# A change to a kernel

A Trainium2 kernel in Tile. Each change is traced through the code before it is run; then its result is given, and at the end why.

## The inputs

From the reference program:

~~~python
D_MODEL = 1024
BATCH = 1
SEQ = 2048
DEPTH = 1
DEC_BATCH = 8
DEC_SEQ = 8
PAST_LEN = 2048
PAGE_SIZE = 128
HEAD_DIM = 64
MIX_WIDTH = D_MODEL
A_W = MIX_WIDTH // 2
B_W = MIX_WIDTH - A_W
H_ATTN = A_W // HEAD_DIM
H_RWKV = B_W // HEAD_DIM
BRANCHES = ((128, 1), (512, 4), (2048, 16))
MAX_WINDOW = 2048
MAX_DIL = 16
Q_BLOCK = 128
NUM_BUCKETS = 32
MAX_DISTANCE = 2048
LORA_W = 64
LORA_A = 64
LORA_G = 160
N_SHIFT = 3 * B_W + LORA_W + LORA_A + LORA_G
N_IN = 3 * A_W + N_SHIFT
D_FF = 4 * D_MODEL
RMS_EPS = 1e-6
GN_EPS = 64e-5
NEG_INF = -1e30
kernel_name = 'hybrid_dilated_attn_rwkv7_step'
f32 = jnp.float32
_drawn_inputs = setup_inputs
def setup_inputs(seed: int = 0) -> dict:
    key = jax.random.key(seed)
    ks = jax.random.split(key, 32)
    L = DEPTH
    lw = min(MAX_WINDOW, PAST_LEN)
    nrm = lambda kk, shape, s: jax.random.normal(kk, shape, f32) * s
    return {
        'x_prompt': nrm(ks[0], (BATCH, SEQ, D_MODEL), 1.0),
        'x_sample': nrm(ks[1], (DEC_BATCH, DEC_SEQ, D_MODEL), 1.0),
        'cache_k_win': nrm(ks[2], (L, DEC_BATCH, lw, H_ATTN, HEAD_DIM), 1.0),
        'cache_v_win': nrm(ks[3], (L, DEC_BATCH, lw, H_ATTN, HEAD_DIM), 1.0),
        'state_wkv': nrm(ks[4], (L, DEC_BATCH, H_RWKV, HEAD_DIM, HEAD_DIM), 0.3),
        'state_shift': nrm(ks[5], (L, DEC_BATCH, N_SHIFT), 1.0),
        'bias_table': nrm(ks[6], (NUM_BUCKETS, H_ATTN), 0.5),
        'ln1_g': 1.0 + nrm(ks[7], (L, D_MODEL), 0.02),
        'w_in': nrm(ks[8], (L, D_MODEL, N_IN), D_MODEL ** -0.5),
        'q_norm_g': 1.0 + nrm(ks[9], (L, HEAD_DIM), 0.02),
        'k_norm_g': 1.0 + nrm(ks[10], (L, HEAD_DIM), 0.02),
        'mu_shift': jax.random.uniform(ks[11], (L, N_SHIFT), f32),
        'w0': jax.random.uniform(ks[12], (L, B_W), f32, -6.0, 1.0),
        'w_lora2': nrm(ks[13], (L, LORA_W, B_W), 0.1),
        'a0': nrm(ks[14], (L, B_W), 0.5),
        'a_lora2': nrm(ks[15], (L, LORA_A, B_W), 0.1),
        'g_lora2': nrm(ks[16], (L, LORA_G, B_W), LORA_G ** -0.5),
        'k_k': 0.85 + nrm(ks[17], (L, B_W), 0.05),
        'k_a': 1.0 + nrm(ks[18], (L, B_W), 0.05),
        'r_k': nrm(ks[19], (L, H_RWKV, HEAD_DIM), 0.1),
        'lnx_g': 1.0 + nrm(ks[20], (L, B_W), 0.02),
        'lnx_b': nrm(ks[21], (L, B_W), 0.02),
        'w_out': nrm(ks[22], (L, D_MODEL, D_MODEL), D_MODEL ** -0.5),
        'ln2_g': 1.0 + nrm(ks[23], (L, D_MODEL), 0.02),
        'w_mlp1': nrm(ks[24], (L, D_MODEL, D_FF), D_MODEL ** -0.5),
        'w_mlp2': nrm(ks[25], (L, D_FF, D_MODEL), D_FF ** -0.5),
    }
def setup_inputs(seed=0):
    import zlib
    import numpy as np
    out = dict(_drawn_inputs(seed))
    spreads = {}
    factors = {'q_norm_g': 154.715,
     'lnx_g': 21.77,
     'lnx_b': 23.059,
     'ln2_g': 9.632,
     'bias_table': 7.164,
     'r_k': 5.125}
    for name, (base, spread) in spreads.items():
        noise = np.random.default_rng([zlib.crc32(name.encode()), seed]).standard_normal(out[name].shape)
        drawn = base * np.exp(spread * noise) if base else spread * noise
        out[name] = __import__('jax').numpy.asarray(drawn.astype(out[name].dtype))
    for name, factor in factors.items():
        out[name] = (out[name] * factor).astype(out[name].dtype)
    return out
~~~

## The kernel

This version passes the check below. Parts that the changes do not touch are left out, as marked.

~~~python
from contextlib import ExitStack
import math
import numpy as np
import concourse.bass as bass
import concourse.tile as tile
from concourse import mybir
F32 = mybir.dt.float32
F32R = mybir.dt.float32r
AF = mybir.ActivationFunctionType
ALU = mybir.AluOpType
AX = mybir.AxisListType
PSUM = bass.MemoryType.PSUM
DRAM = bass.MemoryType.DRAM
P = 128
D = 1024
KT = D // P
T = 2048
NS = 64
NG = 4
GT = 512
UT = 256
C = 32
DECAY = math.exp(-0.5)
NEG = -1e30
def bc(ap, axis, n):
    a = ap.unsqueeze(axis)
    shape = list(a.shape)
    shape[axis] = n
    return a.broadcast_to(shape)
def host_inputs(inp):
# ... lines 31 to 47 left out
    def fm(a, n):
        z = np.zeros(n * P, np.float32)
        z[:a.size] = np.asarray(a).ravel()
        return f(z.reshape(n, P).T)
# ... lines 52 to 55 left out
    out["qkg"] = f(np.stack([np.tile(inp["q_norm_g"][0], 2), np.tile(inp["k_norm_g"][0], 2)], 1))
# ... lines 57 to 76 left out
    for ty in range(2):
# ... lines 78 to 83 left out
        for ty in range(2):
# ... lines 85 to 98 left out
def _bucket(dist):
    dist = np.maximum(dist, 0)
    large = 16 + (np.log(np.maximum(dist, 1) / 16) / math.log(2048 / 16) * 16).astype(np.int32)
    return np.where(dist < 16, dist, np.minimum(large, 31)).astype(np.int32)
BRANCH = ((128, 1), (512, 4), (2048, 16))
def _onehot():
    z = np.zeros((33, 3, 384), np.float32)
    for b, (w, d) in enumerate(BRANCH):
        for x in range(384):
            j = 255 - x
            if 0 <= j <= 128:
                z[_bucket(np.array(j * d)), b, x] = 1
            else:
                z[32, b, x] = NEG
    return z
def _sample_onehot():
    z = np.zeros((33, 3 * 528 + 1544), np.float32)
    def put(col, dist, d):
        j = dist // d
        if dist % d == 0 and 0 <= j <= 128:
            z[_bucket(np.array(dist)), col] = 1
        else:
            z[32, col] = NEG
# ... lines 122 to 127 left out
OUTS = {
# ... lines 129 to 137 left out
def build(tc, I, O, dbg=None, upto=9):
    nc = tc.nc
    ctx = ExitStack()
    with ctx:
        _build(ctx, tc, nc, I, O, dbg or {}, upto)
def _build(ctx, tc, nc, I, O, dbg, upto):
    V, S, PE, G = nc.vector, nc.scalar, nc.tensor, nc.gpsimd
    def stt(out, in0, scalar, in1, op0, op1):
        V.scalar_tensor_tensor(out=out, in0=in0, scalar=scalar, in1=in1, op0=op0, op1=op1)
    def tsc(out, in0, s1, s2, op0, op1):
        V.tensor_scalar(out, in0, s1, s2, op0, op1)
    def tt(out, a, b, op):
        V.tensor_tensor(out, a, b, op)
    def act(out, in_, func, bias=0.0, scale=1.0, **kw):
        S.activation(out, in_, func, bias=bias, scale=scale, **kw)
    def pool(**kw):
        if kw.get("space") is not DRAM:
            kw["reuse_waits"] = "tile"
        return tc.tile_pool(**kw)
# ... lines 157 to 159 left out
    ident = const.tile([P, P], F32, name="ident")
    ones = const.tile([P, P], F32, name="ones")
    G.memset(ones, 1.0)
    mhalf = const.tile([P, 32], F32, name="mhalf")
# ... lines 164 to 166 left out
    ln1 = c1.tile([P, KT], F32, name="ln1")
    def cload(name, shape=None, eng=nc.sync):
        t = c1.tile(list(I[name].shape) if shape is None else shape, F32, name="c_" + name)
        eng.dma_start(out=t, in_=I[name])
        return t
    qhD = dram.tile([4, P, T], F32, name="qhD")
    qlD = dram.tile([4, P, T], F32, name="qlD")
    khD = dram.tile([4, P, T], F32, name="khD")
    klD = dram.tile([4, P, T], F32, name="klD")
    vD = dram.tile([T, 512], F32, name="vD")
    vSD = dram.tile([NS, 512], F32, name="vSD")
    qSD = dram.tile([4, P, NS], F32, name="qSD")
    kSD = dram.tile([4, P, NS], F32, name="kSD")
    xsD = dram.tile([15, P, T + NS], F32, name="xsD")
    mixA = dram.tile([4, P, T + NS], F32, name="mixA")
    mixR = dram.tile([4, P, T + NS], F32, name="mixR")
    rw = ph1.enter_context(pool(name="rw", bufs=1))
    rw2 = ph1.enter_context(pool(name="rw2", bufs=2))
    rw3 = ph1.enter_context(pool(name="rw3", bufs=2))
    drw = ph1.enter_context(pool(name="drw", bufs=2, space=DRAM))
# ... lines 187 to 192 left out
    NZ = 3
    ND = 4
    zt = [rw.tile([P, 2, 4, 64], F32, name=f"z{i}") for i in range(NZ)]
    for z in zt:
        G.memset(z, 0.0)
    dt_ = [rw.tile([P, 2, 4, 64], F32, name=f"d{i}") for i in range(ND)]
    tz_ = [rw.tile([P, 2, 4, 4, C], F32, name=f"tz{i}") for i in range(2)]
    for z in tz_:
        G.memset(z, 0.0)
    def ms():
        return pms.tile([P, 512], F32, name="ms", tag="ms")
    def cs_():
        return pch.tile([P, 512], F32, name="cs", tag="cs")
    def pj():
        return ppj.tile([P, 512], F32, name="pj", tag="pj")
    def split(src, hi, lo):
        act(hi, src, AF.Copy)
        tt(lo, src, hi.bitcast(F32), ALU.subtract)
    def norm1(g):
        n = GT + NS if g == 0 else GT
        ntile = 5 if g == 0 else 4
        ssq2 = rw2.tile([P, 2, 5], F32, name="ssq")
        V.memset(ssq2, 1.0)
        ssq = ssq2
        if g == 0:
            xb = nt.tile([P, KT, GT + NS], F32, name="xb", tag="nl").rearrange("p k t -> p (k t)")
        for i in range(ntile):
# ... lines 220 to 226 left out
            for hf in range(2):
                xt = wp.tile([P, 512], F32, name="xt", tag="qn", bufs=3)
# ... lines 229 to 236 left out
        rst = rw2.tile([P, 5], F32, name="rst")
        G.tensor_tensor(rst, ssq, mhalf[:, 0:5], ALU.pow)
        rb = [pj(), pj()] if g == 0 else [pj()]
        for i in range(ntile):
            m = P if i < 4 else NS
            dg = rw2.tile([P, P], F32, name="dg")
            tsc(dg[:m, :m], ident[:m, :m], rst[:m, i:i + 1], None, ALU.mult, ALU.bypass)
            PE.matmul(rb[i // 4][:, (i % 4) * P:(i % 4) * P + m], ones[:m], dg[:m, :m], start=True, stop=True)
        nh = nt.tile([P, KT, GT + NS], F32R, name="nh")
        nl = nt.tile([P, KT, GT + NS], F32R, name="nl")
        for k in range(KT):
            xg = wp.tile([P, GT + NS], F32, name="xg", tag="xg", bufs=3)
# ... lines 249 to 254 left out
    def wpanel(src, m):
        sh = list(src.shape)
        wr = wp.tile(sh, F32, name="wr", tag="wr")
        nc.sync.dma_start(out=wr, in_=src)
        wh = wp.tile(sh, F32R, name="wh", tag="wh", bufs=5)
        wl = wp.tile(sh, F32R, name="wl", tag="wl", bufs=5)
        split(wr[:, :, :m], wh[:, :, :m], wl[:, :, :m])
        return wh, wl
    def rproj(g, j, nh, nl):
# ... lines 264 to 274 left out
        dst = wp.tile([P, GT + NS], F32, name="xst", tag="xg", bufs=3)
        for ps, (c0, n) in zip(pss_, chunks):
# ... lines 277 to 291 left out
    def lora_prep(xl, n):
        th = rw.tile([P, UT], F32, name="th", tag="t0")
        act(th[0:64, :n], xl[0:64, :n], AF.Tanh)
        sw = rw.tile([P, UT], F32R, name="sw")
        act(sw[0:64, :n], th[0:64, :n], AF.Copy)
        tt(sw[64:128, :n], th[0:64, :n], sw[0:64, :n].bitcast(F32), ALU.subtract)
        sa = rw.tile([P, UT], F32R, name="sa")
        act(sa[64:128, :n], xl[64:128, :n], AF.Copy)
        tt(sa[0:64, :n], xl[64:128, :n], sa[64:128, :n].bitcast(F32), ALU.subtract)
        return sw, sa
    def gate_prep(gt, x1, x2, n):
        sgh = rw.tile([P, UT], F32R, name="sgh", tag="t1")
        sgl = rw.tile([P, UT], F32R, name="sgl", tag="t2")
        sgt = rw.tile([96, UT], F32R, name="sgt", tag="t3")
        t = rw.tile([P, UT], F32, name="gt", tag="t0")
# ... lines 307 to 309 left out
        t2 = rw.tile([P, UT], F32, name="gt2", tag="t0")
# ... lines 311 to 323 left out
    def prep(st, p, n, r, k, v, sample):
        nch = n // C
        L1, BK, GC, qP, b1, gt, vsc = st["L1"], st["BK"], st["GC"], st["qP"], st["b1"], st["gt"], st["vsc"]
        sw, sa = st["lora"]
        c3 = lambda ap: ap.rearrange("p (c t) -> p c t", t=C)
# ... lines 329 to 332 left out
        t0 = rw.tile([P, UT], F32, name="t0", tag="t0")
# ... lines 334 to 338 left out
        Gm = rw.tile([P, 8, C + 1], F32, name="Gm", tag="Gm")
        G.memset(Gm[:, :nch, 0:1], 1.0)
        act(Gm[:, :nch, 1:], c3(t0[:, :n]), AF.Exp, scale=-DECAY)
        t1 = rw.tile([P, UT], F32, name="t1", tag="t1")
# ... lines 343 to 347 left out
        t2 = rw.tile([P, UT], F32, name="t2", tag="t2")
        act(t2[:, :n], za[:, :n], AF.Tanh, bias=a0h[:, p:p + 1], scale=0.5)
        t3 = rw.tile([P, UT], F32, name="t3", tag="t3")
        act(t3[:, :n], t2[:, :n], AF.Identity, bias=oka[:, p:p + 1], scale=hka[:, p:p + 1])
        tt(t3[:, :n], t3[:, :n], k, ALU.mult)
        tt(BK[:, p, :nch, C:], c3(t3[:, :n]), c3(t1[:, :n]), ALU.mult)
        stt(t1[:, :n], k, hkk[:, p:p + 1], t1[:, :n], ALU.mult, ALU.mult)
        stt(BK[:, p, :nch, :C], c3(t2[:, :n]), 1.0, c3(t1[:, :n]), ALU.add, ALU.mult)
        for ty, rr in ((0, slice(0, 64)), (1, slice(64, 128))):
            stt(L1[rr, ty, p, :nch, :C], c3(k)[rr], nkk[rr, p:p + 1], Gm[rr, :nch, :C], ALU.mult, ALU.mult)
            tt(L1[rr, ty, p, :nch, C:], c3(r)[rr], Gm[rr, :nch, 1:], ALU.mult)
        act(t2[:, :n], k, AF.Square, scale=kkv[:, p:p + 1])
        ssp = ms()
        for c in range(nch):
            PE.matmul(ssp[32 * p:32 * p + 32, c:c + nch + 1:nch], t2[:, c * C:(c + 1) * C], sel2, start=True, stop=True, tile_position=(0, 32 * p))
        tsc(qP[32 * p:32 * p + 32, :2 * nch], ssp[32 * p:32 * p + 32, :2 * nch], 1e-24, None, ALU.max, ALU.bypass)
# ... lines 364 to 376 left out
        vs = rw.tile([P, 2, P], F32, name="vs", bufs=2)
        act(vs[:, :n // P, :].rearrange("p i f -> p (i f)"), vt[:, :n], AF.Copy)
        nc.sync.dma_start(out=vsc[0:n].rearrange("(i q) f -> q i f", q=P)[:, :, ps_], in_=vs[:, :n // P, :])
    bvD = dram.tile([8, P, 3, 384], F32, name="bvD")
    NSV = 3 * 528 + 1544
    svD = dram.tile([8, 8, NSV], F32, name="svD")
    def bias_vectors():
        btab = c1.tile([33, 8], F32, name="btab")
        nc.sync.dma_start(out=btab, in_=I["btab"])
        bv1 = dram.tile([8, 3, 384], F32, name="bv1")
        def by_distance(src, n):
            oh = wp.tile([P, 512], F32, name="oh", tag="qn", bufs=3)
            nc.sync.dma_start(out=oh[:33, :n], in_=src)
            ps = pj()
            PE.matmul(ps[:8, :n], btab, oh[:33, :n], start=True, stop=True)
            sb = wp.tile([P, 512], F32, name="sb", tag="qn", bufs=3)
            act(sb[:8, :n], ps[:8, :n], AF.Copy)
            return sb
# ... lines 395 to 403 left out
    def new_unit():
        return dict(
            L1=rw2.tile([P, 2, 4, 8, 64], F32, name="L1"),
            BK=rw2.tile([P, 4, 8, 64], F32, name="BK"),
            GC=rw2.tile([P, 4, 8], F32, name="GC"),
            qP=rw2.tile([P, 16], F32, name="qP"),
            b1=rw2.tile([P, 4, UT], F32, name="b1"),
            gt=rw2.tile([P, 4, UT], F32, name="gt"),
            vsc=drw.tile([UT, 512], F32, name="vsc"),
        )
    def core(st, n, sample, g, fill):
        nch = n // C
        L1, BK, GC, qP, b1, gt, vsc = st["L1"], st["BK"], st["GC"], st["qP"], st["b1"], st["gt"], st["vsc"]
        np_ = 8 * nch
        V.reciprocal(qP[:, :2 * nch], qP[:, :2 * nch])
        qt = ms()
        PE.transpose(qt[:2 * nch, :P], qP[:, :2 * nch], ident)
        qts = rw2.tile([16, P], F32, name="qts")
        act(qts[:2 * nch], qt[:2 * nch, :P], AF.Copy)
        qd = drw.tile([16, P], F32, name="qd")
        nc.sync.dma_start(out=qd[:2 * nch], in_=qts[:2 * nch])
        qv = rw2.tile([P, C], F32, name="qv")
        nc.sync.dma_start(out=qv[:np_], in_=qd[:2 * nch].rearrange("a (p s) -> (a p) s", s=C))
        mtd = drw.tile([2, nch, 4, C, C], F32, name=f"mtd{nch}")
        for p in range(4):
            for h in range(nch // 8):
                ps = ms()
                for c in range(8):
                    cc = h * 8 + c
                    o = slice(c * 64, (c + 1) * 64)
                    PE.matmul(ps[64:128, o], BK[0:64, p, cc, :], L1[0:64, 0, p, cc, :], start=True, stop=True, tile_position=(0, 64))
                    PE.matmul(ps[0:64, o], BK[64:128, p, cc, :], L1[64:128, 1, p, cc, :], start=True, stop=True, tile_position=(64, 0))
                cs = slice(h * 8, h * 8 + 8)
                for ty, rr in ((0, slice(64, 128)), (1, slice(0, 64))):
                    tt(L1[rr, ty, p, cs, :], ps[rr, :].rearrange("p (c t) -> p c t", t=64), bc(cmask[rr], 1, 8), ALU.mult)
                fill(1)
            for ty, r0 in ((0, 64), (1, 0)):
                nc.sync.dma_start(out=mtd[ty, :, p].rearrange("c s t -> s c t"), in_=L1[r0:r0 + C, ty, p, :nch, :C])
        mt = rw.tile([P, C, C], F32, name="mt", tag="mt")
        nc.sync.dma_start(out=mt[:np_], in_=mtd.rearrange("y c p s t -> (y c p) s t"))
        for ty, r0 in ((0, 64), (1, 0)):
            G.memset(L1[r0:r0 + C, ty, :, :nch, :C], 0.0)
        def dprep(c, ci):
            tp = cs_()
            tpv = tp.rearrange("p (a f) -> p a f", a=4)
            for p in range(4):
                PE.transpose(tpv[:, p, :], BK[:, p, c:c + 2, :].rearrange("p c t -> p (c t)"), ident)
            de, do = dt_[ci % ND], dt_[(ci + 1) % ND]
            act(de[64:128, 0], tpv[0:64, :, 0:64], AF.Copy)
            act(de[0:64, 1], tpv[0:64, :, 64:128], AF.Copy)
            act(do[64:128, 0], tpv[64:128, :, 0:64], AF.Copy)
            act(do[0:64, 1], tpv[64:128, :, 64:128], AF.Copy)
        def vload(c, ci):
            z = zt[ci % NZ]
            vv = vsc[c * C:(c + 1) * C].rearrange("t (p f) -> t p f", p=4)
            nc.sync.dma_start(out=z[96:128, 0], in_=vv[:, :, 0:64])
            nc.sync.dma_start(out=z[32:64, 1], in_=vv[:, :, 64:128])
            if sample:
                nc.sync.dma_start(out=z[0:64, 0], in_=I["wkv0"][0:64, c])
                nc.sync.dma_start(out=z[64:128, 1], in_=I["wkv0"][64:128, c])
        ci0 = core.count
# ... lines 465 to 469 left out
        xt = mt
        tmp = rw.tile([P, 256], F32, name="itmp")
        L = 8 if sample else C
        for s in range(1, L - 1):
# ... lines 474 to 476 left out
            tt(xt[:np_, 0:s, s + 1:L], xt[:np_, 0:s, s + 1:L], tv, ALU.add)
            fill(1)
        V.memset(xt[:np_].rearrange("p a b -> p (a b)")[:, 0:C * C:C + 1], 1.0)
        xtd = drw.tile([2, nch, 4, C, C], F32, name=f"xtd{nch}")
        nc.sync.dma_start(out=xtd.rearrange("y c p s t -> (y c p) s t"), in_=xt[:np_])
        def tload(c, ci):
            tz = tz_[(ci // 4) % 2]
            for p in range(4):
                for ty in range(2):
                    nc.sync.dma_start(out=tz[32 * p:32 * p + 32, ty, p], in_=xtd[ty, c:c + 4, p].rearrange("c s t -> s c t"))
        tload(0, ci0)
        fill(7)
        def norm(c, yps):
            y8 = yps.rearrange("p c t f -> p (c t) f")
            mean = rw2.tile([P, 8], F32, name="mean")
            V.tensor_reduce(mean, y8, AX.X, ALU.add)
            tsc(mean, mean, 1.0 / 64, None, ALU.mult, ALU.bypass)
            yc = rw.tile([P, 8, 64], F32, name="yc", tag="w", bufs=3)
            tt(yc, y8, bc(mean, 2, 64), ALU.subtract)
            yield
            ysq = rw.tile([P, 8, 64], F32, name="ysq", tag="w", bufs=3)
            act(ysq, yc, AF.Square)
            yield
            var = rw2.tile([P, 8], F32, name="var")
            V.tensor_reduce(var, ysq, AX.X, ALU.add)
            tsc(var, var, 1.0 / 64, 64e-5, ALU.mult, ALU.add)
            rs = rw2.tile([P, 8], F32, name="rs")
            G.tensor_tensor(rs, var, mhalf[:, 0:8], ALU.pow)
            yield
            yield
            tt(yc, yc, bc(rs, 2, 64), ALU.mult)
            yield
            yt = cs_()
            ytv = yt.rearrange("p (h c t) -> p c h t", h=4, c=4)
            for i in range(4):
                PE.transpose(ytv[:, i], yc[:, 2 * i:2 * i + 2, :].rearrange("p a f -> p (a f)"), ident)
            mo = rw.tile([P, 4, P], F32, name="mo", tag="w", bufs=3)
            yield
            if sample:
                cs = slice((c - 3) * 8, (c + 1) * 8)
                for p in range(4):
                    y3 = yt[:, p * P:(p + 1) * P].rearrange("p (b i) -> p b i", i=C)[:, :, :8]
                    c8 = lambda ap: ap.rearrange("p (b i) -> p b i", i=8)
                    stt(c8(mo[:, p, :C]), y3, lxg[:, p:p + 1], c8(gt[:, p, cs]), ALU.mult, ALU.mult)
                tt(mo[:, :, :C], mo[:, :, :C], b1[:, :, cs], ALU.add)
                nc.sync.dma_start(out=mixR[:, :, T + (c - 3) * 8:T + (c + 1) * 8].rearrange("h p t -> p h t"), in_=mo[:, :, :C])
            else:
                cs = slice((c - 3) * C, (c + 1) * C)
                for p in range(4):
                    stt(mo[:, p, :], yt[:, p * P:(p + 1) * P], lxg[:, p:p + 1], gt[:, p, cs], ALU.mult, ALU.mult)
                tt(mo, mo, b1[:, :, cs], ALU.add)
                t0_ = g * UT + (c - 3) * C
                nc.sync.dma_start(out=mixR[:, :, t0_:t0_ + P].rearrange("h p t -> p h t"), in_=mo)
        pend = []
        def slot(n):
            for it in pend[:1]:
                if next(it, 0) == 0:
                    pend.remove(it)
            fill(n)
        yps = None
        for c in range(nch):
            ci = ci0 + c
            tz = tz_[(ci // 4) % 2]
            z, zn, d = zt[ci % NZ], zt[(ci + 1) % NZ], dt_[ci % ND]
            pu = pch.tile([P, 512], F32, name="pu")
            pa = pu[:, 0:128].rearrange("p (t f) -> p t f", t=2)
            ua = pu[:, 256:512].rearrange("p (h f) -> p h f", h=4)
            sp = pu[:, 0:256].rearrange("p (h f) -> p h f", h=4)
            for ty in range(2):
                for p in range(4):
                    PE.matmul(pa[32 * p:32 * p + 32, ty], L1[:, ty, p, c, :C], z[:, ty, p], start=True, stop=True, tile_position=(0, 32 * p))
            pq = rw2.tile([P, 2, 64], F32, name="pq")
            tt(pq, pa, bc(qP[:, :2 * nch].rearrange("p (t c) -> p t c", t=2)[:, :, c], 2, 64), ALU.mult)
            slot(1)
            for p in range(4):
                for ty, r0 in ((0, 64), (1, 0)):
                    PE.matmul(ua[r0:r0 + C, p], tz[:, ty, p, c % 4, :], pq[:, ty], start=True, stop=True, tile_position=(0, r0))
            act(z[64:96, 0], ua[64:96], AF.Copy)
            act(z[0:32, 1], ua[0:32], AF.Copy)
            if c % 2 == 0 and c + 2 < nch:
                dprep(c + 2, ci + 2)
            slot(1)
            for p in range(4):
                for ty, r0 in ((0, 0), (1, 64)):
                    PE.matmul(sp[r0:r0 + 64, p], d[:, ty, p], z[:, ty, p], start=True, stop=True, tile_position=(0, r0))
            if sample:
                so = rw.tile([P, 4, 64], F32, name="so", tag="w", bufs=3)
                tt(so, sp, bc(GC[:, :, c], 2, 64), ALU.mult)
                nc.sync.dma_start(out=O["o_wkvs"][c], in_=so)
            else:
                tt(zn[0:64, 0], sp[0:64], bc(GC[0:64, :, c], 2, 64), ALU.mult)
# ... lines 568 to 571 left out
            if c % 4 == 0:
                yps = pch.tile([P, 4, 2, 64], F32, name="yps")
            for ty in range(2):
                for p in range(4):
                    PE.matmul(yps[32 * p:32 * p + 32, c % 4, ty], L1[:, ty, p, c, C:], z[:, ty, p], start=True, stop=True, tile_position=(0, 32 * p))
            if c + 2 < nch:
                vload(c + 2, ci + 2)
            if c % 4 == 2 and c + 2 < nch:
                tload(c + 2, ci + 2)
            if c % 4 == 3:
                pend.append(norm(c, yps))
            slot(1)
        while pend:
            slot(1)
    core.count = 0
    def proj(g, nh, nl):
        for j in (12, 13, 14, 4, 0, 8, 5, 1, 9, 6, 2, 10, 7, 3, 11):
            rproj(g, j, nh, nl)
        return nh, nl
    def unit(g):
        st = new_unit()
        def load(j, tag):
            t = rw3.tile([P, UT], F32, name=tag, tag=tag)
            m = 32 if j == 14 else P
            nc.sync.dma_start(out=t[:m], in_=xsD[j, :m, g * UT:(g + 1) * UT])
            return t
# ... lines 598 to 604 left out
    def sample_unit():
# ... lines 606 to 608 left out
        def padded(j, tag):
            c = rw3.tile([P, NS], F32, name="xsc", bufs=2)
            nc.sync.dma_start(out=c, in_=xsD[j, :, T:])
            t = rw3.tile([P, UT], F32, name=tag, tag=tag)
            G.memset(t, 0.0)
            G.tensor_copy(pad(t), cmp_(c))
            return t
        st["lora"] = lora_prep(padded(12, "xr"), 256)
        x1 = rw3.tile([P, UT], F32, name="xk", tag="xk")
# ... lines 618 to 624 left out
    def qkv(g, nh, nl):
        ntile = 5 if g == 0 else 4
        for cp in range(6):
# ... lines 628 to 641 left out
            if cp >= 4:
                for i in range(ntile):
                    m = P if i < 4 else NS
                    vo = wp.tile([P, 256], F32, name="vo", tag="vo")
# ... lines 646 to 656 left out
            ss = wp.tile([P, 5, 4], F32, name="qss")
            qn = []
            for i in range(0, ntile, 2):
                t = wp.tile([P, 2, 256], F32, name="qn", tag="qn", bufs=3)
# ... lines 661 to 666 left out
            for i in range(0, ntile, 2):
                m, w = (P, 2) if i < 4 else (NS, 1)
                sq = wp.tile([P, 2, 256], F32, name="qsq", tag="xg", bufs=3)
# ... lines 670 to 672 left out
            rs = wp.tile([P, 5, 4], F32, name="qrs")
# ... lines 674 to 677 left out
            for pp in range(2):
# ... lines 679 to 683 left out
                hi = wp.tile([P, 512], F32R, name="qhi", tag="xg", bufs=3)
                act(hi, tp, AF.Copy, scale=gg)
                lo = wp.tile([P, 512], F32R, name="qlo", tag="xg", bufs=3)
# ... lines 687 to 690 left out
                if not isq:
                    ko = wp.tile([P, 512], F32, name="ko", tag="xg", bufs=3)
                    act(ko, tp, AF.Copy, scale=gg)
                    nc.sync.dma_start(out=O["o_kT"][p, :, g * GT:(g + 1) * GT], in_=ko)
            if g == 0:
# ... lines 696 to 700 left out
                qs_ = wp.tile([P, 2, NS], F32, name="qks", tag="vo")
# ... lines 702 to 706 left out
    def pump(it):
        def fill(n):
            for _ in range(n):
                next(it, None)
        return fill
# ... lines 712 to 714 left out
    mu1 = c1.tile([P, 15], F32, name="mu1")
    tsc(mu1, mu, -1.0, 1.0, ALU.mult, ALU.add)
    sho = c1.tile([P, 15, 9], F32, name="sho")
    V.memset(sho, 0.0)
    carry = sho[:, :, 8]
    pv = const.tile(list(I["pv"].shape), F32, name="c_pv")
# ... lines 721 to 724 left out
    cmask = cload("cmask")
    rmask = c1.tile([P, 256], mybir.dt.bfloat16, name="rmask")
    G.memset(rmask, 1.0)
    G.memset(rmask[:, 0:256:C], 0.0)
    w0h = c1.tile([P, 4], F32, name="w0h")
    tsc(w0h, pv[:, 0, :], 0.5, None, ALU.mult, ALU.bypass)
    a0h = c1.tile([P, 4], F32, name="a0h")
    tsc(a0h, pv[:, 1, :], 0.5, None, ALU.mult, ALU.bypass)
    hkk = c1.tile([P, 4], F32, name="hkk")
    tsc(hkk, pv[:, 2, :], 0.5, None, ALU.mult, ALU.bypass)
    nkk = c1.tile([P, 4], F32, name="nkk")
    tsc(nkk, pv[:, 2, :], -1.0, None, ALU.mult, ALU.bypass)
    hka = c1.tile([P, 4], F32, name="hka")
    tsc(hka, pv[:, 3, :], 0.5, None, ALU.mult, ALU.bypass)
    oka = c1.tile([P, 4], F32, name="oka")
    tsc(oka, pv[:, 3, :], -0.5, 1.0, ALU.mult, ALU.add)
    kkv, rkv_, lxg, lxb = pv[:, 2, :], pv[:, 4, :], pv[:, 5, :], pv[:, 6, :]
    gq = c1.tile([P, 1], F32, name="gq")
    tsc(gq, qkg[:, 0:1], 0.125, None, ALU.mult, ALU.bypass)
    gk = qkg[:, 1:2]
    lws = c1.tile([P, 512], F32R, name="lws")
    las = c1.tile([P, 512], F32R, name="las")
    lwl = c1.tile([P, 512], F32R, name="lwl")
    lgh = c1.tile([P, 512], F32R, name="lgh")
    lgl = c1.tile([P, 512], F32R, name="lgl")
    lgt = c1.tile([96, 512], F32R, name="lgt")
    a_ = wp.tile([P, 512], F32, name="lwa", tag="qn", bufs=3)
# ... lines 752 to 759 left out
    b_ = wp.tile([P, 512], F32, name="lgb", tag="qn", bufs=3)
# ... lines 761 to 763 left out
    b2 = wp.tile([P, 512], F32, name="lgb2", tag="qn", bufs=3)[:32]
# ... lines 765 to 769 left out
        for ty in range(2):
# ... lines 771 to 792 left out
    at = ph2.enter_context(pool(name="at", bufs=1))
# ... lines 794 to 798 left out
    def cols(ap, b, i, both):
        if b == 0:
            return ap[:, (i - both) * P:(i + 1) * P]
        if b == 1:
            g, q = i // 4, i % 4
            return ap[:, (g - both) * 512 + q:(g + 1) * 512:4]
        return ap[:, i:T:16]
    def evac(dst, src):
        evac.n += 1
        if evac.n % 2 == 0:
            act(dst, src, AF.Copy)
        else:
            V.tensor_copy(dst, src)
    evac.n = 0
    def kq_load(p):
        klo = kq.tile([P, T], F32R, name="klo", tag="kq")
        K = []
        for ty in range(2):
            rr = slice(ty * 64, ty * 64 + 64)
            kst = kq.tile([P, T], F32R, name=f"kst{ty}", tag="kq")
            qst = kq.tile([P, T], F32R, name=f"qst{ty}", tag="kq")
# ... lines 820 to 825 left out
    def bias_load(p, b):
        bts = []
        for ty in range(2):
            bt = ae.tile([P, 256], F32, name=f"bt{b}{ty}")
            nc.sync.dma_start(out=bt, in_=bass.AP(tensor=bvD.tensor, offset=bvD.offset + (2 * p + ty) * P * 1152 + b * 384 + 127, ap=[[1151, P], [1, 256]]))
            bts.append(bt)
        return bts
    def v_loads():
        for p in range(4):
            fs = slice(p * P, (p + 1) * P)
            for b in range(3):
                sv = vD.rearrange(("(i m) f -> m i f", "(g m q) f -> m g q f", "(m r) f -> m r f")[b], **({"m": P}, {"m": P, "q": 4}, {"r": 16})[b])
                for grp in range(4):
                    vt = ar.tile([P, 4, P], F32, name="vt", bufs=4)
                    nc.sync.dma_start(out=vt, in_=sv[:, grp, :, fs] if b == 1 else sv[:, grp * 4:grp * 4 + 4, fs])
                    yield vt
    vgen = v_loads()
    vq = []
    def next_v():
        while len(vq) < 3:
            v = next(vgen, None)
            if v is None:
                break
            vq.append(v)
        return vq.pop(0)
    def attention(p, pump, ahead):
        K, klo = ahead.pop(("kq", p))
        st = at.tile([P, 2, 3, 4, 2, 4], F32, name="st", bufs=2)
        ob = [at.tile([P, T], F32, name=f"ob{b}", bufs=2 if b == 0 else 1) for b in range(3)]
        for b in range(3):
# ... lines 856 to 862 left out
            for grp in range(4):
                vp, vt = vt, next_v()
                o = ppo.tile([P, 512], F32, name="o")
                for t2 in range(0, 4, 2 if b < 2 else 4):
# ... lines 867 to 869 left out
                    for ty in range(2):
                        kst, qst = K[ty]
                        rr = slice(ty * 64, ty * 64 + 64)
                        ps = psc.tile([P, 512], F32, name="sc")
                        e = ae.tile([P, 512], F32, name="e", bufs=4)
# ... lines 875 to 893 left out
                    for e, blocks in work:
                        pt = ppt.tile([P, 512], F32, name="pt")
                        pts = at.tile([P, 512], F32, name="pts", bufs=4)
# ... lines 897 to 915 left out
    def merge(p, ob, st):
        for ty in range(2):
# ... lines 918 to 921 left out
        sw = at.tile([P, 6, P], F32, name="sw")
        ps = pax.tile([P, 512], F32, name="ax", tag="ax")
# ... lines 924 to 935 left out
        ps = pax.tile([P, 512], F32, name="ax", tag="ax")
# ... lines 937 to 941 left out
        def nat(x, b):
            v = sw[:, 2 * b + x]
            return v if b == 0 else v.rearrange("c (q n) -> c n q", q=(0, 4, 16)[b])
        def alike(ap, b):
            return ap if b == 0 else ap.rearrange("c (n q) -> c n q", q=(0, 4, 16)[b])
        nall = at.tile([P, P], F32, name="nall")
# ... lines 948 to 950 left out
        sc = at.tile([P, 3, P], F32, name="scw")
# ... lines 952 to 955 left out
        dn = at.tile([P, P], F32, name="dn")
        dm = at.tile([P, P], F32, name="dm")
# ... lines 958 to 965 left out
        wh = at.tile([P, 2, 3, P], F32R, name="wh2", tag="sw")
        act(wh[:, 0], sc, AF.Copy)
        tt(wh[:, 1], sc, wh[:, 0].bitcast(F32), ALU.subtract)
        wD = dat.tile([6, 4, 8, P], F32, name="wD")
        for g in range(4):
            nc.sync.dma_start(out=wD[:, g].rearrange("a r n -> r a n"), in_=wh[32 * g:32 * g + 8].rearrange("p x b n -> p (x b) n").bitcast(F32))
        wr = at.tile([16, 3, 512], F32R, name="wrow")
# ... lines 973 to 976 left out
        for g in range(4):
            cs = slice(g * 512, (g + 1) * 512)
            for b in range(3):
                ps = pax.tile([P, 512], F32, name="ax", tag="ax")
# ... lines 981 to 990 left out
    wsel = at.tile([16, 4, P], F32R, name="wsel")
    wsel0 = at.tile([16, 4, P], F32, name="wsel0", tag="pts", bufs=4)
    nc.sync.dma_start(out=wsel0, in_=I["wsel"])
    act(wsel, wsel0, AF.Copy)
    mcon = at.tile([P, 300], F32, name="mcon")
# ... lines 996 to 998 left out
    zst = at.tile([P, 2, 4, 4, 32], F32, name="zst")
    G.memset(zst, 0.0)
    mv2 = at.tile([P, 2, 2, 4, 4, 8], F32, name="mv2")
    sbias = sat.tile([P, 136 + 520 + 1288], F32, name="sbias")
# ... lines 1003 to 1005 left out
        r0 = 32 * (h // 2) + 8 * (h % 2)
# ... lines 1007 to 1012 left out
    qSs = sat.tile([P, 4, NS], F32, name="qSs", tag="pts", bufs=2)
    nc.sync.dma_start(out=qSs, in_=qSD.rearrange("h p t -> p h t"))
    kSs = sat.tile([P, 4, NS], F32, name="kSs")
    nc.sync.dma_start(out=kSs, in_=kSD.rearrange("h p t -> p h t"))
    qbd = sat.tile([P, 8, 4, 32], F32, name="qbd")
    G.memset(qbd, 0.0)
    for ty in range(2):
        rr = slice(ty * 64, ty * 64 + 64)
        for p in range(4):
            G.tensor_copy(qbd[rr, :, p, ty * 8:ty * 8 + 8], qSs[rr, p].rearrange("p (b i) -> p b i", i=8))
    attS = sat.tile([P, 4, NS], F32, name="attS")
    def sample_attention(b):
        pr = sat.tile([P, 136 + 520 + 1288], F32, name="pr")
        p1, p4, p16 = pr[:, 0:136], pr[:, 136:656], pr[:, 656:]
        nm = sat.tile([P, 3], F32, name="snm", bufs=2)
        dn = sat.tile([P, 3], F32, name="sdn", bufs=2)
        runs = (
            (0, 512, ((0, p1, sb1, 384, 0, 128), (1, p4, sb4, 0, 0, 512), (2, p16, sb16, 0, 0, 512))),
            (512, 512, ((2, p16, sb16, 0, 520, 512),)),
            (1024, 256, ((2, p16, sb16, 0, 1032, 256),)),
        )
        new = ((0, p1, sb1, 256, 128, 8), (1, p4, sb4, 256, 512, 8), (2, p16, sb16, 256, 512, 8))
        seen = set()
        for k0, n, parts in runs:
            ps = psc.tile([P, 512], F32, name="sc")
            for p in range(4):
                kt = sat.tile([P, 512], F32, name="kt", bufs=4)
# ... lines 1040 to 1050 left out
        al = sat.tile([P, 1], F32, name="sal", bufs=2)
        V.tensor_reduce(al, nm, AX.X, ALU.min)
        w = sat.tile([P, 3], F32, name="sw3", bufs=2)
# ... lines 1054 to 1063 left out
        o = pax.tile([P, 512], F32, name="ax", tag="ax")
        blocks = [(i * P, P, i) for i in range(4)] + [(520 + i * P, P, 4 + i) for i in range(6)] + [(512, 8, None)]
        for q0 in range(0, 11, 4):
            bl = blocks[q0:q0 + 4]
            pt = ppt.tile([P, 512], F32, name="pt")
            pts = sat.tile([P, 512], F32, name="pts", bufs=2)
# ... lines 1070 to 1077 left out
            for y, (c0, n, kb) in enumerate(bl):
                if kb is None:
                    vt = sat.tile([P, 512], F32, name="vSs", tag="vtS", bufs=3)[:8]
                    nc.sync.dma_start(out=vt, in_=vSD[b * 8:b * 8 + 8])
                else:
                    vt = sat.tile([P, 512], F32, name="vtS", bufs=3)
# ... lines 1084 to 1087 left out
        os_ = sat.tile([P, P], F32, name="os")
        act(os_, o[:, :P], AF.Copy)
        yield
        tp = ppt.tile([P, 512], F32, name="pt")
        PE.transpose(tp[:, :P], os_, ident)
        for ty in range(2):
# ... lines 1094 to 1096 left out
    def late(n):
        for _ in range(n):
            yield
    def chain(*its):
        for it in its:
            yield from it
# ... lines 1103 to 1105 left out
        def pump():
            for it, n in zip(streams, (2, 2)):
                for _ in range(n):
                    next(it, None)
# ... lines 1110 to 1122 left out
    NT = T + NS
# ... lines 1124 to 1127 left out
    h = hp.tile([P, KT, NT], F32, name="h")
    ln2 = hp.tile([P, KT], F32, name="ln2")
    nc.sync.dma_start(out=ln2, in_=I["ln2"])
    ssq = [hp.tile([P, 9], F32, name=f"ssq{i}") for i in range(2)]
    rst = [hp.tile([P, 9], F32, name=f"rst{i}") for i in range(2)]
    for t in ssq:
        V.memset(t, 1.0)
    def mpanel(src):
        wr = mw.tile([P, 4, P], F32, name="wr", tag="wr", bufs=4)
        nc.sync.dma_start(out=wr, in_=src)
        wh = mw.tile([P, 4, P], F32R, name="wh", tag="wh", bufs=4)
        wl = mw.tile([P, 4, P], F32R, name="wl", tag="wl", bufs=4)
        split(wr, wh, wl)
        return wh, wl
    def square_sums(i, ps):
        c0 = i * P if i < 9 else 1088 + (i - 9) * P
        m = NS if i == 8 else P
        sa = mw.tile([P, 4, P], F32, name="sq", tag="mt2")
        sb = mw.tile([P, 4, P], F32, name="sq", tag="mt2")
# ... lines 1147 to 1157 left out
    with pool(name="wo", bufs=1) as wo, pool(name="wo2", bufs=2) as wo2, pool(name="pwo", bufs=5, space=PSUM) as pwo, pool(name="pst", bufs=1, space=PSUM) as pst:
        woh = wo.tile([P, KT, D], F32R, name="woh")
        wol = wo.tile([P, KT, D], F32R, name="wol")
        order = (4, 5, 6, 7, 0, 1, 2, 3)
        for k in order:
            for o in range(0, D, 512):
                wr = wo2.tile([P, 512], F32, name="wor", bufs=3)
# ... lines 1165 to 1169 left out
        for n in (424, 422, 422, 422, 422):
            mh = wo2.tile([P, KT, 424], F32R, name="mh", bufs=1)
            ml = wo2.tile([P, KT, 424], F32R, name="ml", bufs=1)
            for k in order:
                src = (mixA if k < 4 else mixR)[k % 4]
                mr = wo2.tile([P, 424], F32, name="mr", bufs=3)
# ... lines 1176 to 1181 left out
            for o in range(KT):
                xt = wo2.tile([P, 424], F32, name="xr3")
                nc.sync.dma_start(out=xt[:, :n], in_=I["xh"][:, o, c0:c0 + n])
                ps = pwo.tile([P, 512], F32, name="pwo")
# ... lines 1186 to 1192 left out
            while tile_ < 17 and ends[tile_] <= c0 < NT:
                square_sums(tile_, pst.tile([P, 512], F32, name="pst"))
                tile_ += 1
    with pool(name="mm", bufs=1) as mm, pool(name="pm1", bufs=4, space=PSUM) as pm1, pool(name="pm2", bufs=4, space=PSUM) as pm2:
        def normed(half):
            base, ns = halves[half]
            nh_ = sum(ns)
            mh = mm.tile([P, KT, 1088], F32R, name="mmh")
            ml = mm.tile([P, KT, 1088], F32R, name="mml")
            nb = (nh_ + P - 1) // P
            step = 3 if half == 0 else 4
            for i0 in range(0, nb, step):
                rb = pm1.tile([P, 512], F32, name="pm1")
                n = 0
                for i in range(i0, min(nb, i0 + step)):
                    m = min(P, nh_ - i * P)
                    dg = mw.tile([P, P], F32, name="dg2")
# ... lines 1210 to 1212 left out
                for k in range(KT):
                    t = mw.tile([P, 512], F32, name="mt2")
# ... lines 1215 to 1219 left out
        while tile_ < 17:
            square_sums(tile_, pm2.tile([P, 512], F32, name="pm2"))
            tile_ += 1
        for half, (base, ns) in enumerate(halves):
            mh, ml = nxt
            offs = [sum(ns[:i]) for i in range(len(ns))]
            for fc in range(8):
                hs = []
                for f in range(4):
                    fh = mm.tile([P, 1088], F32R, name="fh", bufs=4)
                    fl = mm.tile([P, 1088], F32R, name="fl", bufs=4)
                    pss = [pm1.tile([P, 512], F32, name="pm1") for _ in ns]
# ... lines 1232 to 1239 left out
                    for ps, c0, n in zip(pss, offs, ns):
                        r = mw.tile([P, 512], F32, name="rl", tag="rl")
# ... lines 1242 to 1247 left out
                for o in range(KT):
                    wh, wl = mpanel(I["w2"][fc, o])
                    for c0, n in zip(offs, ns):
                        ps = pm2.tile([P, 512], F32, name="pm2")
# ... lines 1252 to 1261 left out
def kernel(**inputs):
    import concourse.bacc as bacc
    from concourse.bass_utils import run_bass_kernel_spmd
    host = host_inputs({k: np.asarray(v) for k, v in inputs.items()})
    nc = bacc.Bacc("TRN2", target_bir_lowering=False, num_devices=1)
    I = {n: nc.dram_tensor("in_" + n, a.shape, mybir.dt.from_np(a.dtype), kind="ExternalInput").ap() for n, a in host.items()}
    O = {n: nc.dram_tensor("out_" + n, sh, F32, kind="ExternalOutput").ap() for n, sh in OUTS.items()}
    with tile.TileContext(nc, schedule_with_timeline_sim=True) as tc:
        build(tc, I, O)
    r = run_bass_kernel_spmd(nc, [{"in_" + n: a for n, a in host.items()}], core_ids=[0])
    return outputs({n: np.asarray(r.results[0]["out_" + n]) for n in OUTS})
# ... lines 1273 to 1292 left out
~~~

## The check

Each version is built for the chip and then run in the instruction-level simulator with its race detector on. The run must end, and the outputs must be finite and agree with the reference within bounds. A version can fail by a data race, a semaphore race, a deadlock, NaN or inf, wrong values, a read of memory that it has not written, or a refusal by the build. The simulator fills memory that was never written with NaN and refuses most reads of bytes that still belong to an earlier tile. Tile gives a tile its slot at its first write; tiles of one tag take their slots in the order in which the code first writes them, while other ready work may be reordered; a deadlock over slots is found when the kernel is built.

## Change 1, to the kernel above

~~~diff
--- before.py
+++ after.py
@@ -196,9 +196,8 @@
     for z in zt:
         G.memset(z, 0.0)
     dt_ = [rw.tile([P, 2, 4, 64], F32, name=f"d{i}") for i in range(ND)]
-    tz_ = [rw.tile([P, 2, 4, 4, C], F32, name=f"tz{i}") for i in range(2)]
-    for z in tz_:
-        G.memset(z, 0.0)
+    tw = rw.tile([P, 4, 2, 4, C], F32, name="tw")
+    G.memset(tw, 0.0)
     def ms():
         return pms.tile([P, 512], F32, name="ms", tag="ms")
     def cs_():
@@ -239,7 +238,7 @@
         rb = [pj(), pj()] if g == 0 else [pj()]
         for i in range(ntile):
             m = P if i < 4 else NS
-            dg = rw2.tile([P, P], F32, name="dg")
+            dg = rw2.tile([P, P], F32, name="dg", bufs=1)
             tsc(dg[:m, :m], ident[:m, :m], rst[:m, i:i + 1], None, ALU.mult, ALU.bypass)
             PE.matmul(rb[i // 4][:, (i % 4) * P:(i % 4) * P + m], ones[:m], dg[:m, :m], start=True, stop=True)
         nh = nt.tile([P, KT, GT + NS], F32R, name="nh")
@@ -354,8 +353,8 @@
         stt(t1[:, :n], k, hkk[:, p:p + 1], t1[:, :n], ALU.mult, ALU.mult)
         stt(BK[:, p, :nch, :C], c3(t2[:, :n]), 1.0, c3(t1[:, :n]), ALU.add, ALU.mult)
         for ty, rr in ((0, slice(0, 64)), (1, slice(64, 128))):
-            stt(L1[rr, ty, p, :nch, :C], c3(k)[rr], nkk[rr, p:p + 1], Gm[rr, :nch, :C], ALU.mult, ALU.mult)
-            tt(L1[rr, ty, p, :nch, C:], c3(r)[rr], Gm[rr, :nch, 1:], ALU.mult)
+            stt(L1[rr, 0, ty, :, p], c3(k)[rr], nkk[rr, p:p + 1], Gm[rr, :nch, :C], ALU.mult, ALU.mult)
+            tt(L1[rr, 1, ty, :, p], c3(r)[rr], Gm[rr, :nch, 1:], ALU.mult)
         act(t2[:, :n], k, AF.Square, scale=kkv[:, p:p + 1])
         ssp = ms()
         for c in range(nch):
@@ -403,7 +402,7 @@
                 nc.sync.dma_start(out=svD[:, i, c:c + n], in_=sb[:8, :n])
     def new_unit():
         return dict(
-            L1=rw2.tile([P, 2, 4, 8, 64], F32, name="L1"),
+            L1=rw2.tile([P, 2, 2, 8, 4, C], F32, name="L1"),
             BK=rw2.tile([P, 4, 8, 64], F32, name="BK"),
             GC=rw2.tile([P, 4, 8], F32, name="GC"),
             qP=rw2.tile([P, 16], F32, name="qP"),
@@ -418,31 +417,34 @@
         V.reciprocal(qP[:, :2 * nch], qP[:, :2 * nch])
         qt = ms()
         PE.transpose(qt[:2 * nch, :P], qP[:, :2 * nch], ident)
-        qts = rw2.tile([16, P], F32, name="qts")
+        qts = rw.tile([16, P], F32, name="qts")
         act(qts[:2 * nch], qt[:2 * nch, :P], AF.Copy)
         qd = drw.tile([16, P], F32, name="qd")
         nc.sync.dma_start(out=qd[:2 * nch], in_=qts[:2 * nch])
         qv = rw2.tile([P, C], F32, name="qv")
         nc.sync.dma_start(out=qv[:np_], in_=qd[:2 * nch].rearrange("a (p s) -> (a p) s", s=C))
-        mtd = drw.tile([2, nch, 4, C, C], F32, name=f"mtd{nch}")
+        mtd = drw.tile([2, 8, 4, C, C], F32, name="mtd")
         for p in range(4):
-            for h in range(nch // 8):
-                ps = ms()
-                for c in range(8):
-                    cc = h * 8 + c
-                    o = slice(c * 64, (c + 1) * 64)
-                    PE.matmul(ps[64:128, o], BK[0:64, p, cc, :], L1[0:64, 0, p, cc, :], start=True, stop=True, tile_position=(0, 64))
-                    PE.matmul(ps[0:64, o], BK[64:128, p, cc, :], L1[64:128, 1, p, cc, :], start=True, stop=True, tile_position=(64, 0))
-                cs = slice(h * 8, h * 8 + 8)
-                for ty, rr in ((0, slice(64, 128)), (1, slice(0, 64))):
-                    tt(L1[rr, ty, p, cs, :], ps[rr, :].rearrange("p (c t) -> p c t", t=64), bc(cmask[rr], 1, 8), ALU.mult)
-                fill(1)
+            ps = ms()
+            for c in range(8):
+                o = slice(c * 64, (c + 1) * 64)
+                PE.matmul(ps[64:128, o], BK[0:64, p, c, :], L1[0:64, :, 0, c, p, :], start=True, stop=True, tile_position=(0, 64))
+                PE.matmul(ps[0:64, o], BK[64:128, p, c, :], L1[64:128, :, 1, c, p, :], start=True, stop=True, tile_position=(64, 0))
+            for ty, rr in ((0, slice(64, 128)), (1, slice(0, 64))):
+                tt(L1[rr, :, ty, :, p], ps[rr, :].rearrange("p (c a t) -> p a c t", t=C, a=2), bc(cmask[rr].rearrange("p (a t) -> p a t", a=2), 2, 8), ALU.mult)
+            fill(1)
             for ty, r0 in ((0, 64), (1, 0)):
-                nc.sync.dma_start(out=mtd[ty, :, p].rearrange("c s t -> s c t"), in_=L1[r0:r0 + C, ty, p, :nch, :C])
+                nc.sync.dma_start(out=mtd[ty, :, p].rearrange("c s t -> s c t"), in_=L1[r0:r0 + C, 0, ty, :, p])
         mt = rw.tile([P, C, C], F32, name="mt", tag="mt")
         nc.sync.dma_start(out=mt[:np_], in_=mtd.rearrange("y c p s t -> (y c p) s t"))
         for ty, r0 in ((0, 64), (1, 0)):
-            G.memset(L1[r0:r0 + C, ty, :, :nch, :C], 0.0)
+            G.memset(L1[r0:r0 + C, 0, ty], 0.0)
+        aT = rw.tile([P, 8, 2, P], F32, name="aT")
+        for c in range(0, 8, 2):
+            ps = ms()
+            for i in range(4):
+                PE.transpose(ps[:, i * P:(i + 1) * P], L1[:, 0, i % 2, c + i // 2].rearrange("p a t -> p (a t)"), ident)
+            act(aT[:, c:c + 2].rearrange("p c y m -> p (c y m)"), ps, AF.Copy)
         def dprep(c, ci):
             tp = cs_()
             tpv = tp.rearrange("p (a f) -> p a f", a=4)
@@ -477,24 +479,28 @@
             tt(xt[:np_, 0:s, s + 1:L], xt[:np_, 0:s, s + 1:L], tv, ALU.add)
             fill(1)
         V.memset(xt[:np_].rearrange("p a b -> p (a b)")[:, 0:C * C:C + 1], 1.0)
-        xtd = drw.tile([2, nch, 4, C, C], F32, name=f"xtd{nch}")
+        tt(xt[:np_], xt[:np_], bc(qv[:np_], 2, C), ALU.mult)
+        xtd = drw.tile([2, 8, 4, C, C], F32, name="xtd")
         nc.sync.dma_start(out=xtd.rearrange("y c p s t -> (y c p) s t"), in_=xt[:np_])
-        def tload(c, ci):
-            tz = tz_[(ci // 4) % 2]
-            for p in range(4):
-                for ty in range(2):
-                    nc.sync.dma_start(out=tz[32 * p:32 * p + 32, ty, p], in_=xtd[ty, c:c + 4, p].rearrange("c s t -> s c t"))
-        tload(0, ci0)
+        for c in range(0, 8, 2):
+            if c % 4 == 0:
+                for p in range(4):
+                    for ty in range(2):
+                        nc.sync.dma_start(out=tw[32 * p:32 * p + 32, :, ty, p], in_=xtd[ty, c:c + 4, p].rearrange("c s t -> s c t"))
+            ps = ms()
+            for i in range(4):
+                PE.matmul(ps[:, i * P:(i + 1) * P], aT[:, c + i // 2, i % 2], tw[:, (c + i // 2) % 4, i % 2].rearrange("p a t -> p (a t)"), start=True, stop=True)
+            act(L1[:, 0, :, c:c + 2].rearrange("p y c a t -> p c y (a t)"), ps.rearrange("p (c y m) -> p c y m", c=2, y=2), AF.Copy)
         fill(7)
         def norm(c, yps):
             y8 = yps.rearrange("p c t f -> p (c t) f")
             mean = rw2.tile([P, 8], F32, name="mean")
             V.tensor_reduce(mean, y8, AX.X, ALU.add)
             tsc(mean, mean, 1.0 / 64, None, ALU.mult, ALU.bypass)
-            yc = rw.tile([P, 8, 64], F32, name="yc", tag="w", bufs=3)
+            yc = rw.tile([P, 8, 64], F32, name="yc", tag="w", bufs=2)
             tt(yc, y8, bc(mean, 2, 64), ALU.subtract)
             yield
-            ysq = rw.tile([P, 8, 64], F32, name="ysq", tag="w", bufs=3)
+            ysq = rw.tile([P, 8, 64], F32, name="ysq", tag="w", bufs=2)
             act(ysq, yc, AF.Square)
             yield
             var = rw2.tile([P, 8], F32, name="var")
@@ -510,7 +516,7 @@
             ytv = yt.rearrange("p (h c t) -> p c h t", h=4, c=4)
             for i in range(4):
                 PE.transpose(ytv[:, i], yc[:, 2 * i:2 * i + 2, :].rearrange("p a f -> p (a f)"), ident)
-            mo = rw.tile([P, 4, P], F32, name="mo", tag="w", bufs=3)
+            mo = rw.tile([P, 4, P], F32, name="mo", tag="w", bufs=2)
             yield
             if sample:
                 cs = slice((c - 3) * 8, (c + 1) * 8)
@@ -536,21 +542,14 @@
         yps = None
         for c in range(nch):
             ci = ci0 + c
-            tz = tz_[(ci // 4) % 2]
             z, zn, d = zt[ci % NZ], zt[(ci + 1) % NZ], dt_[ci % ND]
             pu = pch.tile([P, 512], F32, name="pu")
-            pa = pu[:, 0:128].rearrange("p (t f) -> p t f", t=2)
             ua = pu[:, 256:512].rearrange("p (h f) -> p h f", h=4)
             sp = pu[:, 0:256].rearrange("p (h f) -> p h f", h=4)
-            for ty in range(2):
-                for p in range(4):
-                    PE.matmul(pa[32 * p:32 * p + 32, ty], L1[:, ty, p, c, :C], z[:, ty, p], start=True, stop=True, tile_position=(0, 32 * p))
-            pq = rw2.tile([P, 2, 64], F32, name="pq")
-            tt(pq, pa, bc(qP[:, :2 * nch].rearrange("p (t c) -> p t c", t=2)[:, :, c], 2, 64), ALU.mult)
-            slot(1)
             for p in range(4):
                 for ty, r0 in ((0, 64), (1, 0)):
-                    PE.matmul(ua[r0:r0 + C, p], tz[:, ty, p, c % 4, :], pq[:, ty], start=True, stop=True, tile_position=(0, r0))
+                    PE.matmul(ua[r0:r0 + C, p], L1[:, 0, ty, c, p], z[:, ty, p], start=True, stop=True, tile_position=(0, r0))
+            slot(1)
             act(z[64:96, 0], ua[64:96], AF.Copy)
             act(z[0:32, 1], ua[0:32], AF.Copy)
             if c % 2 == 0 and c + 2 < nch:
@@ -560,7 +559,7 @@
                 for ty, r0 in ((0, 0), (1, 64)):
                     PE.matmul(sp[r0:r0 + 64, p], d[:, ty, p], z[:, ty, p], start=True, stop=True, tile_position=(0, r0))
             if sample:
-                so = rw.tile([P, 4, 64], F32, name="so", tag="w", bufs=3)
+                so = rw.tile([P, 4, 64], F32, name="so", tag="w", bufs=2)
                 tt(so, sp, bc(GC[:, :, c], 2, 64), ALU.mult)
                 nc.sync.dma_start(out=O["o_wkvs"][c], in_=so)
             else:
@@ -573,11 +572,9 @@
                 yps = pch.tile([P, 4, 2, 64], F32, name="yps")
             for ty in range(2):
                 for p in range(4):
-                    PE.matmul(yps[32 * p:32 * p + 32, c % 4, ty], L1[:, ty, p, c, C:], z[:, ty, p], start=True, stop=True, tile_position=(0, 32 * p))
+                    PE.matmul(yps[32 * p:32 * p + 32, c % 4, ty], L1[:, 1, ty, c, p], z[:, ty, p], start=True, stop=True, tile_position=(0, 32 * p))
             if c + 2 < nch:
                 vload(c + 2, ci + 2)
-            if c % 4 == 2 and c + 2 < nch:
-                tload(c + 2, ci + 2)
             if c % 4 == 3:
                 pend.append(norm(c, yps))
             slot(1)
~~~

### Trace

1. Hunks in order.
- a: `tz_` (two tiles) becomes one `tw` [P,4,2,4,32], memset on GpSimd.
- b: `dg` gets bufs=1.
- c: `prep` writes `L1` in the new index order.
- d: `L1` becomes [P,2(a),2(ty),8(c),4(p),32].
- e: `qts` moves to `rw`; `mtd` has a fixed shape; matmul and mask rewritten; memset; new `aT` [P,8,2,128] by PE transposes through `ms()`.
- f: new `xt *= qv`; `tload` removed; `tw` loads, matmuls `aT·tw`, copy into `L1[:,0]`.
- g: tag "w" goes from 3 to 2 slots (`yc`, `ysq`, `mo`, `so`).
- h: `pa`, `pq` and one `slot(1)` move removed; `ua` reads `L1[:,0,...]`.
- i: `yps` reads `L1[:,1,...]`; late `tload` removed.

2. Shapes in `prep`. `L1[rr,0,ty,:,p]` is [64,8,32]. `c3(k)[rr]` is [64,nch,32]. `UT`=256 gives nch=8, and the sample unit calls `lora_prep(..., 256)`. Both match at nch=8. `tw` takes 1024 floats, `tz_` took 2×1024.

3. First matmuls. The moving operand `L1[0:64,:,0,c,p,:]` is [64,2,32] with a step of 1024 elements between a=0 and a=1, well under the 16-bit limit. Output is 64 columns, ordered (a t), as before. The mask `tt` has out [64,a,c,t], in0 `"p (c a t) -> p a c t"`, and mask [64,2,8,32] broadcast on c. Three free dims each; one PSUM input only. It writes the opposite partition half of each ty, so all 128 partitions of a=0 and a=1 are written before the transposes. The memset `L1[r0:r0+C,0,ty]` covers all c and p, as the old one did.

4. Is the algebra kept? Old: pa[(p,s),f] = Σ_k L1[k,ty,p,c,s]·z[k,f]; pq = pa·qP[(p,s),(ty,c)]; ua[t,f] = Σ_s tz[(p,s),t]·pq. New: `aT[(p s),c,y,k]` is the transpose of `L1[:,0,y,c]`, with i%2=y and i//2=c offset, and `"p c y m"` places i = 2·c_off+y. `tw[32p:32p+32,c,ty,p]` is block-diagonal in p, the rest zero from the memset and never rewritten. The product is W[k,(p,t)] = Σ_s L1[k,p,s]·X[s,t]. The scale: `qv` row (a p) with a=(ty c) matches `xt` rows (y c p), and `bc(qv,2,C)` scales xt[row,s,t] by q[row,s]. That is the factor `pq` applied on s. The evacuation maps ps (c y m) to `L1[:,0,y,c,(a t)]`. `ua` then equals the old value.

5. Was `qv` already applied to `xt`? Lines 465-469 and 474-476 are left out; the passing version applied q through `pq` as well, so the printed lines move one factor only. np_=64, and `qv[:64]` is written by its DMA first.

6. `tw` reuse. At c=0 eight DMAs load chunks 0-3; matmuls at c=0,2 read them. At c=4 the DMAs overwrite the same tile. Tile orders those writes after the reads on that tile. Indices: c=6,i=3 gives `aT[:,7,1]`, `tw[:,3,1]`, in range. The `L1[:,0]` overwrite follows the transposes through the `aT` dependency. Each matmul has start=True and its own 128 columns, and nothing accumulates, so clearing bits of the bank harms nothing.

7. Space. Per partition: `aT` +8192 B, `tw` −4096, tag "w" −2048, `pq` −1024, `dg` −512, `qts` −512. Net is zero. The pool totals cannot be formed, and growth is nil.

8. `dg` with one slot: `tsc` write i+1 waits for matmul i, which of the `dg` writes waits only on write i. No cycle.

9. Tag "w" with two slots, prompt unit. Order: `yc`, `ysq`, `mo`. `ysq` frees at `tensor_reduce(var)`, which precedes the first write of `mo` on VectorE. Norms run one at a time (`pend[:1]`). The next `yc` needs the old `yc`, freed by the transposes. Closed for prompt units.

10. Tag "w", sample unit. Here `so` is also taken on every chunk. Is a slot demanded while both holders wait behind it? The slots per chunk: after `ua`, after `dprep`, at the end (lines 568-571 are left out, so a further `slot` there is not visible). Run from c=3:
- c=3: `so`3 written, DMA out. End slot: norm segment 1 writes `yc` (slot A).
- c=4 slot 1: `act(ysq)` takes B once `so`3's DMA ends.
- c=4 slot 2: `tensor_reduce(var, ysq)`; B's last reader.
- c=4: `so`4 write takes B after that reduce, which is earlier in code. Fine.
- c=4 end: empty segment. c=5 slot 1: `tt(yc, yc, rs)`.
- c=5 slot 2: transposes read `yc`; `mo = tile(...)` gets no slot yet.
- c=5: `so`5 needs a slot: B after `so`4's DMA, or A after the transposes. Both earlier in code.
- c=5 end: `mo` written, taking the other slot; read by its DMA.
- c=6,7: `so`6, `so`7 wait on DMAs only. End c=7: `yc`.
No holder depends on a later writer with three slots per chunk.

11. If lines 568-571 hold a fourth `slot`, between `so` and the end: c=3 end writes `yc`; c=4 slots give `ysq`, reduce, then `so`4. The same first three positions result, so `so`4 still follows the reduce. Later `mo` comes after the transposes free `yc`. The old order had `slot` after `pq` and after `dprep`; the count is unchanged, which corrects hunk h: the slot moved rather than vanished. The trailing `while pend` has no `so`. No deadlock either way.

12. PSUM bank of `pu`. `ua` (columns 256-511) is read by ScalarE; the `sp` matmuls write the same bank of the same tile `pu`, and Tile serializes such a same-bank pair of two engines, so they follow. Removing `pq` removes a VectorE read of `pa`; the `ua` matmuls now wait on `z` directly through Tile. All new matmuls use full 128 rows, so no row-tile pair shares a bank. The pair at tile rows 0 and 64 in step 3 writes different quadrants, unchanged.

13. Numerics. The product is reassociated in fp32: q up to 1e24 (clamp 1e-24) for padded zero keys in the sample unit. There `xt` has a diagonal of 1 times 1e24, finite, against zero `aT` rows for k=0. Rows of `aT` from the masked half for padded s are products with L1 a=0, also zero. Zero times 1e24 is zero. Off-diagonals in those rows are zero or small, so no overflow past 3e38.

14. Weighing. No fault follows from the printed lines. The riskiest new access is the two-slot tag "w" in the sample unit, closed by `V.tensor_reduce(var, ysq, ...)` landing before `tt(so, ...)` of c=4. Residual risks are the unseen use of `qv` and builder handling of the 4-D access patterns. The version is expected to pass.

Verdict before the run: it passes the check (chance of passing: 75 in 100).

### Result

The version passed the check.

## Why change 1 passed

A near version failed with a data race:

~~~text
PsumBankConflict: PSUM bank conflict (core 0): PE WRITE(ms_2051) and the earlier PE WRITE(ms_2051) both use PSUM bank 1, partitions 0-31, and nothing orders them: the earlier instruction is PE instruction #1025 and engine PE is only synchronized with PE instructions through #1012. PSUM collision: two Tensor Engine matmuls from different row tiles (stationary operands at SBUF partitions 0 and 32, tiling mode 32x128) write the same PSUM bank quadrant (partitions 0-127 and 0-127) without ordering. The PE array runs different row tiles of one tiling mode concurrently; on trn2 this is NRT error 1004 (PSUM_COLLISION) at 4 or more fp32 columns per matmul and silently wrong sums at 1-2 columns.
[cut]
~~~

From that version to this one (the hunks that bear on the fault; 3 others are left out):

~~~diff
--- before.py
+++ after.py
@@ -197,4 +197,6 @@
         G.memset(z, 0.0)
     dt_ = [rw.tile([P, 2, 4, 64], F32, name=f"d{i}") for i in range(ND)]
+    tw = rw.tile([P, 4, 2, 4, C], F32, name="tw")
+    G.memset(tw, 0.0)
     def ms():
         return pms.tile([P, 512], F32, name="ms", tag="ms")
@@ -481,13 +483,12 @@
         xtd = drw.tile([2, 8, 4, C, C], F32, name="xtd")
         nc.sync.dma_start(out=xtd.rearrange("y c p s t -> (y c p) s t"), in_=xt[:np_])
-        tw = rw.tile([P, 2, 8, C], F32, name="tw")
-        nc.sync.dma_start(out=tw.rearrange("p y c t -> p (y c) t"), in_=xtd.rearrange("y c p s t -> (p s) (y c) t"))
         for c in range(0, 8, 2):
+            if c % 4 == 0:
+                for p in range(4):
+                    for ty in range(2):
+                        nc.sync.dma_start(out=tw[32 * p:32 * p + 32, :, ty, p], in_=xtd[ty, c:c + 4, p].rearrange("c s t -> s c t"))
             ps = ms()
             for i in range(4):
-                for p in range(4):
-                    rr = slice(32 * p, 32 * p + 32)
-                    o = (i * 4 + p) * C
-                    PE.matmul(ps[:, o:o + C], aT[rr, c + i // 2, i % 2], tw[rr, i % 2, c + i // 2], start=True, stop=True, tile_position=(32 * p, 0))
+                PE.matmul(ps[:, i * P:(i + 1) * P], aT[:, c + i // 2, i % 2], tw[:, (c + i // 2) % 4, i % 2].rearrange("p a t -> p (a t)"), start=True, stop=True)
             act(L1[:, 0, :, c:c + 2].rearrange("p y c a t -> p c y (a t)"), ps.rearrange("p (c y m) -> p c y m", c=2, y=2), AF.Copy)
         fill(7)
~~~

The easiest place to break is the new product of `aT` with `tw` into one `ms()` bank. The rule comes from the Trainium skill, page "PSUM — Partial Sum Buffer": two TensorE writes from different row tiles of one tiling mode must not reach one bank and quadrant together, and program order alone does not separate them. The message agrees.

The near version cut each product into four 32-row matmuls with `tile_position=(32 * p, 0)`. All four wrote partitions 0-127 of the same `ps`, 32 columns each. The message names stationary operands at partitions 0 and 32, tiling mode 32x128, in PSUM bank 1. That is likely p=0 and p=1 of this loop.

The passing version contracts over all 128 partitions at once: `PE.matmul(ps[:, i * P:(i + 1) * P], aT[:, c + i // 2, i % 2], ...)`. No row tiles exist there. The separation by p moves into the data. `G.memset(tw, 0.0)` zeroes the tile, and the loads fill only `tw[32 * p:32 * p + 32, :, ty, p]`, so partitions of one p contribute only to that p's 32 columns. The version was not run on a chip.

The trace in hindsight. Step 12 decided it, "All new matmuls use full 128 rows", with step 4's block-diagonal `tw`. Step 14 ranked tag "w" above that.

Step 1, hunk h, has `slot(1)` among things "removed"; it moved below the `ua` matmuls, as step 11 corrected. Step 3's "step of 1024 elements" between a=0 and a=1 is wrong: `L1` is [P, 2, 2, 8, 4, C], so the step is 2·8·4·32 = 2048, which is still well under the 16-bit limit. Step 7's "Net is zero" rests on "`pq` −1024": `pq` is [P, 2, 64] fp32, 512 bytes a slot in two slots, so that holds.

Steps 5, 10, 11 and 13 rested on left-out lines; step 2 took nch=8 from `UT` and from a call in the partly printed sample unit. The result settles, for the simulator, the added `qv` factor on `xt`, the two-slot tag and the 4-D access patterns.

To carry over. When a change adds matmuls with a row `tile_position` that differs between calls, check whether they write the same PSUM bank and quadrant with nothing ordering them. A full 128-row matmul has no such pair; against a zeroed block-diagonal operand it also keeps the values right, provided the zero blocks are written first and never overwritten.
